# A change to a kernel

A Trainium2 kernel in Tile. Each change is traced through the code before it is run; then its result is given, and at the end why.

## The inputs

From the reference program:

~~~python
D_MODEL = 1024
BATCH = 1
SEQ = 256
DEPTH = 2
N_EVEN = (DEPTH + 1) // 2
N_ODD = DEPTH // 2
HEAD_DIM = 64
CONV_W = 3
A_W = D_MODEL // 2
B_W = D_MODEL - A_W
POOL_WINDOWS = (2, 4, 8, 16)
N_POOL = len(POOL_WINDOWS)
POOL_G = B_W // N_POOL
EV_IN_W = 3 * A_W + B_W
MIX_W = A_W + B_W
H_FOX = D_MODEL // (2 * HEAD_DIM)
H_MOBA = D_MODEL // (2 * HEAD_DIM)
H_ATT = H_FOX + H_MOBA
ATT_W = H_ATT * HEAD_DIM
OD_IN_W = 3 * ATT_W + H_FOX
ATTN_SCALE = HEAD_DIM ** -0.5
FOX_Q_BLOCK = 128
MOBA_BLOCK = 256
MOBA_TOPK = 3
MOBA_Q_CHUNK = 32
T5_BUCKETS = 32
T5_MAX_DIST = 128
FORGET_BIAS_INIT = 2.0
D_FF = 2816
RMS_EPS = 1e-6
GRID_W = 64
CTX_LEN = 256
N_MIXERS = 2
N_A = (DEPTH + 1) // 2
N_B = DEPTH // 2
MLA_HEADS = 8
QK_NOPE = 128
QK_ROPE = 64
V_DIM = 128
QK_DIM = QK_NOPE + QK_ROPE
Q_LORA = 384
KV_LORA = 256
ROPE_THETA = 10000.0
Q_BLOCK = 128
GM_CHUNK = 128
GM_GROUPS = 8
GM_HALF = 2 * D_MODEL
GM_GROUP_DIM = GM_HALF // GM_GROUPS
FFN_HIDDEN = 4 * D_MODEL
N_MOD = 6
def setup_inputs(seed=0):
    out = dict(first_inputs(seed))
    for name, value in second_inputs(seed + 1).items():
        if name != "x":
            out[name + "_2"] = value
    return out
def setup_inputs(seed=0):
    import zlib
    import numpy as np
    out = dict(_drawn_inputs(seed))
    spreads = {}
    factors = {'ffn_conv_b': 7.127,
     'ctx_2': 3.587,
     'norm_mix_g_2': 3.264,
     'mla_q_a_norm_2': 8.0,
     'mla_kv_a_norm_2': 8.0,
     'mla_q_norm_2': 8.0,
     'mla_k_norm_2': 8.0,
     'gm_ln_g_2': 5.544,
     'gm_ln_b_2': 24.295,
     'gm_bs_2': 5.722,
     'norm_ffn_g_2': 4.521}
    for name, (base, spread) in spreads.items():
        noise = np.random.default_rng([zlib.crc32(name.encode()), seed]).standard_normal(out[name].shape)
        drawn = base * np.exp(spread * noise) if base else spread * noise
        out[name] = jnp.asarray(drawn.astype(out[name].dtype))
    for name, factor in factors.items():
        out[name] = (out[name] * factor).astype(out[name].dtype)
    return out
~~~

## The kernel

This version passes the check below. Parts that the changes do not touch are left out, as marked.

~~~python
import math
from contextlib import ExitStack
import numpy as np
import concourse.bass as bass
import concourse.tile as tile
from concourse import mybir
from concourse._compat import with_exitstack
F32 = mybir.dt.float32
F32R = mybir.dt.float32r
AF = mybir.ActivationFunctionType
ALU = mybir.AluOpType
AX = mybir.AxisListType
P = 128
T = 256
D = 1024
KT = D // P
EPS = 1e-6
NFF = 22
BIG = 1e30
KEEP_LAST = 2
HOLD = 1
CTX_AT = 4
P_IN_W = 4
STATS_AT = (0, 1, 2, 0, 0, 0, 0, 0)
ROOT_AT = 4
POST_STATS_AT = (2, 4, 5)
U_AFTER = ((0, 1), (), (2, 3), (4, 5, 6, 7))
PLAN_POST, PLAN_MOD, PLAN_CTX = "ffff", "fffn", "faaa"
RESCALE_AT = (0, 0, 0, 0, 0, 0, 0, 1, 0, 1, 0, 2, 1, 2, 1)
OD_TAKE_Q = [0] * 7 + [1] * 4
OD_TAKE_PV = [0] * 8 + [1, 0, 0]
OD_TAKE_S = [0] * 8 + [1, 1, 0]
GM_TAKE = [0, 0] + [2] * 6
ADA_OD = [1, 1, 0, 1, 1, 2, 2, 1, 0, 0, 1]
ADA_MLA = [1, 0, 0, 0, 0, 0, 1, 1, 0]
ADA_GMV = [3, 3, 4, 3]
ADA_GM = [1, 1, 2, 1, 1, 0, 0, 0]
NPIECE = 394
EV_COL = {"b": 0, "c": 512, "v": 1024, "p": 1536}
def _lay_in(w, c0):
    return w[:, c0 : c0 + P].reshape(-1, P, P).transpose(1, 0, 2).reshape(P, -1)
def _lay_out(w, k):
    return w[k * P : (k + 1) * P, :]
def _lay_tm(w, kp, c0, n):
    return w[2 * kp * P : (2 * kp + 2) * P, c0 : c0 + n].reshape(2, P, n).transpose(1, 0, 2).reshape(P, 2 * n)
def _piece(i, label):
    kind, *a = label
    if kind == "ev_in":
        return _lay_in(i["ev_w_in"][0], EV_COL[a[0]] + a[1] * P)
    if kind == "ev_pool":
        return i["ev_pool_w"][0].transpose(1, 0, 2).reshape(P, 4 * P)
    if kind == "ev_out":
        return _lay_out(i["ev_w_out"][0], a[0])
    if kind == "ffn_in":
        return _lay_in(i["ffn_w_in"][a[0]], a[1] * NFF * P + a[2] * P)
    if kind == "ffn_out":
        return _lay_out(i["ffn_w_out"][a[0]], a[1])
    if kind == "od_v":
        return _lay_tm(i["od_w_in"][0], a[1], 2048 + a[0] * 512, 512)
    if kind == "od_in":
        return _lay_in(i["od_w_in"][0], a[0] * 1024 + a[1] * P)
    if kind == "od_f":
        w = np.zeros((P, 8, P), np.float32)
        w[:, :, :8] = i["od_w_in"][0][:, 3072:].reshape(8, P, 8).transpose(1, 0, 2)
        return w.reshape(P, 1024)
    if kind == "od_out":
        return _lay_out(i["od_w_out"][0], a[0])
    if kind == "kv_a":
        return _lay_in(i["mla_wkv_a_2"][0], a[0] * P)
    if kind == "kv_pe":
        w = np.zeros((P, 8, P), np.float32)
        w[:, :, :64] = i["mla_wkv_a_2"][0][:, 256:320].reshape(8, P, 64).transpose(1, 0, 2)
        return w.reshape(P, 1024)
    if kind == "q_a":
        return _lay_in(i["mla_wq_a_2"][0], a[0] * P)
    if kind == "q_pe":
        w = i["mla_wq_b_2"][0].reshape(3, P, 8, 192)[:, :, 4 * a[0] : 4 * a[0] + 4, 128:]
        return w.reshape(3, P, 2, P).transpose(1, 2, 0, 3).reshape(P, 768)
    if kind == "q_n":
        w = i["mla_wq_b_2"][0].reshape(3, P, 8, 192)[:, :, 2 * a[0] : 2 * a[0] + 2, :128]
        return w.transpose(1, 2, 0, 3).reshape(P, 768)
    if kind == "kv_b":
        w = i["mla_wkv_b_2"][0].reshape(2, P, 8, 256)[:, :, 2 * a[0] : 2 * a[0] + 2]
        return w.transpose(1, 2, 0, 3).reshape(P, 1024)
    if kind == "wo":
        return _lay_out(i["mla_wo_2"][0], a[0])
    if kind == "w1":
        return _lay_in(i["ffn_w1_2"][a[0]], a[1] * P)
    if kind == "w2":
        return _lay_out(i["ffn_w2_2"][a[0]], a[1])
    if kind == "gm_v":
        return _lay_tm(i["gm_w_in_2"][0], a[1], 2048 + a[0] * 512, 512)
    if kind == "gm_u":
        return _lay_in(i["gm_w_in_2"][0], a[0] * P)
    if kind == "gm_ws":
        return i["gm_ws_2"][0].transpose(2, 0, 1).reshape(P, 1024)
    if kind == "gm_out":
        return _lay_out(i["gm_w_out_2"][0], a[0])
    raise KeyError(kind)
_VEC = [
    ("mixg", 16), ("ffng", 16), ("fing", 8), ("evcw", 12), ("evps", 4), ("fcw", 132), ("fcb", 44),
# ... lines 102 to 104 left out
VOFF = {}
# ... lines 106 to 109 left out
NVEC = _o
# ... lines 111 to 128 left out
PERM = np.concatenate([np.arange(16, 32), np.arange(0, 16), np.arange(48, 64), np.arange(32, 48)])
SIGN = np.concatenate([-np.ones(16), np.ones(16), -np.ones(16), np.ones(16)])
def _rows(i):
    pe = i["mla_k_norm_2"][0, 128:]
    row = np.concatenate([pe, pe[PERM]])
    return np.broadcast_to(row[None], (P, row.size))
NROW = 64 + 64
_CONST = [
# ... lines 137 to 139 left out
COFF = {}
# ... lines 141 to 144 left out
NCONST = _o
NHELD = COFF["maskp"]
# ... lines 147 to 166 left out
    sel = np.zeros((P, 6), f)
# ... lines 168 to 189 left out
def kernel_body(ctx, tc, wst, ada, xin, cin, vec, rows, con, hot, relb, crows, bsin, out, labels):
    nc = tc.nc
    sb = ctx.enter_context(tc.tile_pool(name="sb", bufs=1))
    pp = ctx.enter_context(tc.tile_pool(name="pp", bufs=8, space=bass.MemoryType.PSUM))
    dp = ctx.enter_context(tc.tile_pool(name="dp", bufs=1, space=bass.MemoryType.DRAM))
    BUFS = {"raw": 4, "wh": 4, "wl": 4, "ada": 2, "f1": 5, "f2": 7, "r2": 8, "yq": 8, "b4": 11, "rb": 3, "s": 32}
    def tl(shape, tag, dt=F32, name=None):
        return sb.tile(shape, dt, tag=tag, name=f"{tag}_{len(labels)}_", bufs=BUFS[tag])
    def keep(shape, name, dt=F32):
        return sb.tile(shape, dt, tag=name, name=name, bufs=1)
    def bank(shape=(P, 512)):
        return pp.tile(list(shape), F32, tag="ps", name="ps")
    ACT, V, PE = nc.scalar, nc.vector, nc.tensor
    def small(n):
        return tl([P, n], "s")
    def rawf(ap):
        return ap.bitcast(F32)
    mark = [None]
    hold = [None, 0]
    def split(hi, lo, src):
        ACT.activation(hi, src, AF.Copy)
        V.tensor_sub(lo, src, rawf(hi))
        mark[0] = nc.cur_bb.bb.instructions[-1]
    def mm3(o, lh, ll, rh, rl, start, stop):
        PE.matmul(o, lh, rh, start=start, stop=False, skip_group_check=True)
        PE.matmul(o, lh, rl, start=False, stop=False, skip_group_check=True)
        PE.matmul(o, ll, rh, start=False, stop=stop, skip_group_check=True)
    class Weights:
        raw = None
        early = {}
        def ahead(self, labs, tag=None):
            for lab in labs:
                t = (None, None) if tag is None else (tl([P, 1024], tag, F32R), tl([P, 1024], tag, F32R))
                self.early[lab] = self.next(lab, 1024, *t)
        def next(self, label, n=1024, hi=None, lo=None):
            if label in self.early:
                return self.early.pop(label)
            i = len(labels)
            labels.append(label)
            if i % 2 == 0:
                self.raw = tl([P, 2048], "raw")
                nc.sync.dma_start(self.raw, wst[i // 2])
            src = self.raw[:, (i % 2) * 1024 : (i % 2) * 1024 + n]
            if hi is None:
                hi, lo = tl([P, n], "wh", F32R), tl([P, n], "wl", F32R)
            if isinstance(hi, list):
                for i, t in enumerate(hi):
                    split(t[:, 0, :], t[:, 1, :], src[:, i * 512 : (i + 1) * 512])
            elif hold[1] > 0:
                hold[1] -= 1
                with tc.issue_after(hold[0]):
                    split(hi, lo, src)
            else:
                split(hi, lo, src)
            return hi, lo
    W = Weights()
# ... lines 246 to 253 left out
    def vcol(name, j=0, n=1):
        o = VOFF[name] + j
        return vc[:, o : o + n]
    def cst(name):
        o = COFF[name]
        return cs[:, o : o + dict(_CONST)[name]]
    def table(name, n, tag):
        t = tl([P, n], tag)
        nc.sync.dma_start(t, con[:, COFF[name] : COFF[name] + n])
        return t
    ident, rot, sel, icnt = cst("ident"), cst("rot"), cst("sel"), cst("icnt")
    mhalf = keep([P, 16], "mhalf")
    V.memset(mhalf, -0.5)
# ... lines 267 to 269 left out
    def rsqrt(dst, src, scale, n):
        V.tensor_scalar(dst, src, scale, EPS, op0=ALU.mult, op1=ALU.add)
        nc.gpsimd.tensor_tensor(dst, dst, mhalf[:, :n], op=ALU.pow)
    def colstat(ps, sq, first, last, w=None):
        for b in range(2):
            PE.matmul(ps[:, 2 * b : 2 * b + 2], sq[:, b * P : (b + 1) * P], ones2 if w is None else w,
                      start=first and b == 0, stop=last, skip_group_check=True)
    def fold(sq, prev=None):
        nc.gpsimd.tensor_tensor(sq[:, 0, :], sq[:, 0, :], sq[:, 1, :], op=ALU.add)
        if prev is not None:
            nc.gpsimd.tensor_tensor(sq[:, 0, :], sq[:, 0, :], prev[:, 0, :], op=ALU.add)
    def note(x, q, sq, plan):
        if plan[q] == "a":
            fold(sq, x.late.pop()[0])
        elif plan[q] == "f":
            fold(sq)
        x.late.append((sq, 1 if plan[q] in "fa" else 2, 2 * q))
        x.fed = q
    def stats(x, w=None):
        if x.late:
            sq, n, m = x.late.pop(0)
            for e in range(n):
                colstat(x.ps, sq[:, e, :], x.n == 0, not x.late and x.fed == 3 and e == n - 1, w and w[:, m + e, :])
                x.n += 1
    def stat2(ps, i=0):
        return ps[:, 0:4].rearrange("p (b two) -> p b two", two=2)[:, :, i]
    def row_bcast(r, copy=True):
        ps = bank()
        for b in range(2):
            PE.matmul(ps[:, b * P : (b + 1) * P], r[:, b : b + 1].to_broadcast([P, P]), ident, start=True, stop=True)
        if not copy:
            return ps[:, :T]
        rb = tl([P, T], "rb")
        V.tensor_copy(rb, ps[:, :T])
        return rb
    def xtiles(full=False):
        t = keep([P, KT, T + 2], "xh", F32R), keep([P, KT, T + 2], "xl", F32R)
        return t if full else tuple(a[:, :, :T] for a in t)
    class PostNorm:
        def __init__(self, g, early=False):
            self.g, self.ps, self.n, self.early, self.late = g, None, 0, early, []
            self.plan = "fffn" if early else PLAN_POST
        def feed(self, q):
            if self.ps is None:
                self.ps = bank()
                self.xh, self.xl = xtiles()
            sq = tl([P, 2, T], "f2")
            ACT.activation(sq, h[:, 2 * q : 2 * q + 2, :], AF.Square)
            for e in range(2):
                m = 2 * q + e
                g = self.g[:, m : m + 1]
                if self.early:
                    V.tensor_scalar_mul(self.xh[:, m, :], h[:, m, :], g)
                else:
                    ACT.activation(self.xh[:, m, :], h[:, m, :], AF.Copy, scale=g)
                V.scalar_tensor_tensor(self.xl[:, m, :], h[:, m, :], g, rawf(self.xh[:, m, :]), op0=ALU.mult, op1=ALU.subtract)
            note(self, q, sq, self.plan)
        def stats(self):
            stats(self)
        def finish(self):
            while self.late:
                stats(self)
            self.r = small(2)
            rsqrt(self.r, stat2(self.ps), 1.0 / D, 2)
            self.rb = row_bcast(self.r)
    class ModNorm:
        def __init__(self, src, gs, sh, dst=None, pre=None):
            self.src, self.gs, self.sh, self.dst, self.pre = src, gs, sh, dst, pre
            self.ps, self.n, self.late, self.cols = None, 0, [], None
            self.plan = "nnnn" if pre is not None else PLAN_CTX if dst else PLAN_MOD
        def feed(self, q):
            if self.ps is None:
                self.ps = bank()
                self.gain = self.gs()
                if self.pre is not None:
                    self.cols = keep([P, KT, 2], "cols")
                    V.memset(self.cols, 1.0)
                    V.tensor_mul(self.cols[:, :, 1], self.pre, self.pre)
                    V.tensor_scalar_add(self.cols[:, :, 1], self.cols[:, :, 1], EPS)
                    g2 = small(8)
                    V.tensor_mul(g2, self.gain, self.pre)
                    self.gain = g2
                if self.dst is None:
                    self.uh, self.ul = xtiles(True)
                    self.xh, self.xl = self.uh[:, :, :T], self.ul[:, :, :T]
                    sh = self.sh.unsqueeze(2).to_broadcast([P, KT, 2])
                    split(self.uh[:, :, T:], self.ul[:, :, T:], sh)
                else:
                    self.xh, self.xl = self.dst
            sq = tl([P, 2, T], "f2")
            for e in range(2):
                ACT.activation(sq[:, e, :], self.src(2 * q + e), AF.Square)
            self.mark = nc.cur_bb.bb.instructions[-1]
            note(self, q, sq, self.plan)
            if self.dst is None:
                for m in U_AFTER[q]:
                    g = self.gain[:, m : m + 1]
                    ACT.activation(self.xh[:, m, :], self.src(m), AF.Copy, scale=g)
                    V.scalar_tensor_tensor(self.xl[:, m, :], self.src(m), g, rawf(self.xh[:, m, :]), op0=ALU.mult, op1=ALU.subtract)
        def stats(self):
            stats(self, self.cols)
        def root(self):
            while self.late:
                stats(self, self.cols)
            self.r = r = small(2)
            if self.pre is None:
                rsqrt(r, stat2(self.ps), 1.0 / D, 2)
            else:
                V.tensor_scalar(r, stat2(self.ps, 1), 1.0 / D, EPS * EPS, op0=ALU.mult, op1=ALU.add)
                nc.gpsimd.tensor_tensor(r, r, mhalf[:, :2], op=ALU.pow)
        def finish(self):
            self.rb = row_bcast(self.r, copy=False)
        def high(self, q):
            t = tl([P, 2, T], "f2")
            for e in range(2):
                m = 2 * q + e
                V.scalar_tensor_tensor(t[:, e, :], self.src(m), self.gain[:, m : m + 1], self.rb, op0=ALU.mult, op1=ALU.mult)
                ACT.activation(self.xh[:, m, :], t[:, e, :], AF.Identity, bias=self.sh[:, m : m + 1])
            return t
        def low(self, q, t):
            for e in range(2):
                m = 2 * q + e
                V.scalar_tensor_tensor(self.xl[:, m, :], t[:, e, :], self.sh[:, m : m + 1], rawf(self.xh[:, m, :]), op0=ALU.add, op1=ALU.subtract)
        def split(self):
            t = [self.high(q) for q in range(4)]
            hold[:] = nc.cur_bb.bb.instructions[-1], HOLD
            for q in range(4):
                self.low(q, t[q])
    def raw_pair(w, x, ahead=(), fill=None):
        pb = [bank(), bank()]
        for k in range(KT):
# ... lines 401 to 408 left out
            if k == ROOT_AT:
                x.root()
                x.finish()
        late = fill() if fill else ()
        rb = tl([P, T], "rb")
        ACT.activation(rb, x.rb, AF.Copy)
        x.split()
        for f in late:
            f()
        y, c = tl([P, 2, T], "f2"), small(2)
        for m in range(2):
            V.tensor_copy(c[:, m : m + 1], pb[m][:, T : T + 1])
            V.tensor_mul(y[:, m, :], pb[m][:, :T], rb)
        return y, c
    def in_pair(la, lb, x, w=None, hook=None, lo_last=False):
        ps = bank([P, 2, T])
        if w:
            for k in range(KT):
                if hook and k in POST_STATS_AT:
                    hook()
                s = slice(k * P, (k + 1) * P)
                for m in range(2):
                    if lo_last:
                        PE.matmul(ps[:, m, :], w[m][0][:, s], x.xh[:, k, :], start=k == 0 and m == 0, stop=False, skip_group_check=True)
                        PE.matmul(ps[:, m, :], w[m][1][:, s], x.xh[:, k, :], start=False, stop=False, skip_group_check=True)
                    else:
                        mm3(ps[:, m, :], w[m][0][:, s], w[m][1][:, s], x.xh[:, k, :], x.xl[:, k, :], k == 0 and m == 0, k == KT - 1)
            if lo_last:
                for k in range(KT):
                    s = slice(k * P, (k + 1) * P)
                    for m in range(2):
                        PE.matmul(ps[:, m, :], w[m][0][:, s], x.xl[:, k, :], start=False, stop=k == KT - 1, skip_group_check=True)
        else:
            for m, lab in enumerate((la, lb)):
                wh, wl = W.next(lab)
                for k in range(KT):
                    s = slice(k * P, (k + 1) * P)
                    mm3(ps[:, m, :], wh[:, s], wl[:, s], x.xh[:, k, :], x.xl[:, k, :], k == 0, k == KT - 1)
        return ps
    def tm_block(lab, c, x, w=(), hook=None):
        pb = [bank(), bank()]
        for kp in range(4):
            wh, wl = w[kp] if kp < len(w) else W.next((lab, c, kp))
            if hook and kp >= 1:
                hook()
            for b in range(2):
# ... lines 455 to 460 left out
    class Out:
        def __init__(self, label, ntiles, done, nxt=None):
            self.label, self.left, self.keep_last, self.done, self.nxt = label, ntiles, KEEP_LAST, done, nxt
            self.queue, self.acc, self.first = [], None, True
        def push(self, hi, lo, idx):
            self.queue.append((hi, lo, idx))
        def take(self, n=1):
            for _ in range(n):
                if self.queue and self.left > self.keep_last:
                    self._one()
        def _one(self):
            hi, lo, idx = self.queue.pop(0)
            if self.acc is None:
                self.acc = [bank([P, 2, T]) for _ in range(4)]
            wh, wl = W.next((*self.label, idx))
            for m in range(KT):
                s = slice(m * P, (m + 1) * P)
                mm3(self.acc[m // 2][:, m % 2, :], wh[:, s], wl[:, s], hi, lo, self.first and m % 2 == 0, False)
            self.first = False
            self.left -= 1
        def finish(self, ahead=(), more=()):
            W.ahead(more, "b4")
            while self.left > self.keep_last:
                self._one()
            w = [(W.next((*self.label, idx)), hi, lo) for hi, lo, idx in self.queue]
            ahead = [W.next(lab) for lab in ahead]
            for q in range(4):
                for m in (2 * q, 2 * q + 1):
                    s = slice(m * P, (m + 1) * P)
                    for i, ((wh, wl), hi, lo) in enumerate(w):
                        mm3(self.acc[q][:, m % 2, :], wh[:, s], wl[:, s], hi, lo, False, i == len(w) - 1)
                if self.nxt is not None and q == 3:
                    self.nxt.stats()
                self.done(q, self.acc[q])
                if self.nxt is not None:
                    self.nxt.feed(q)
            return ahead
    mod = [keep([P, 48], "mod0"), keep([P, 48], "mod1")]
    modc = keep([P, 16], "modc")
    def ada_steps():
        junk, ccrow = tl([P, 1024], "b4"), tl([P, 1024], "b4")
        nc.sync.dma_start(crow, crows[0].partition_broadcast(P))
        nc.sync.dma_start(ccrow, crows[1].partition_broadcast(P))
        ACT.activation(crow, crow, AF.Silu)
        ACT.activation(ccrow, ccrow, AF.Silu)
        for l in range(2):
            for c in range(48):
                raw = tl([P, 1024], "ada")
                nc.sync.dma_start(raw, ada[l, c])
                if l == 0 and c < 16:
                    V.tensor_tensor_reduce(junk, raw, ccrow, 1.0, 0.0, ALU.mult, ALU.add, modc[:, c : c + 1])
                    yield
                V.tensor_tensor_reduce(raw, raw, crow, 1.0, 0.0, ALU.mult, ALU.add, mod[l][:, c : c + 1])
                if c % 8 == 7:
                    g = slice(c - 7, c + 1)
                    b = vcol("adab", l * 48 + c - 7, 8)
                    if l == 0 and c < 16:
                        V.tensor_add(modc[:, g], modc[:, g], b)
                    V.tensor_add(mod[l][:, g], mod[l][:, g], b)
# ... lines 520 to 522 left out
    def ada_step(n=1):
        for _ in range(max(0, n)):
            if ada_n[0] < 112:
                with tc.issue_after(mark[0]):
                    next(ada_it)
                ada_n[0] += 1
    def mvec(t, s):
        return t[:, s * 8 : s * 8 + 8]
    def gain(g, t, s):
        def make():
            o = small(8)
            V.scalar_tensor_tensor(o, mvec(t, s), 1.0, g, op0=ALU.add, op1=ALU.mult)
            return o
        return make
    toep = []
    def make_toeplitz():
        ht = tl([32, 384], "f2")
        nc.sync.dma_start(ht, hot[:32])
        nc.sync.dma_start(rl, relb)
        nc.sync.dma_start(rw, rows)
        ps = bank()
        PE.matmul(ps[:8, :384], rl, ht, start=True, stop=True)
        mk = tl([8, 384], "f2")
        nc.sync.dma_start(mk, hot[32:40])
        tv = tl([8, 384], "f2")
        V.tensor_add(tv, ps[:8, :384], mk)
        scr = dp.tile([8, 512], F32, name="scr_t5")
        nc.sync.dma_start(scr[:, :384], tv)
        for i in range(2):
            t = tl([P, 4, T], "b4")
            src = bass.AP(tensor=scr.tensor, offset=scr.offset + i * 4 * 512, ap=[[1, P], [512, 4], [1, T]])
            nc.sync.dma_start(t, src)
            toep.append(t)
    def conv3(dst, src, w, bias=None):
        if bias is None:
            ACT.activation(dst, src, AF.Copy, scale=w[2])
        else:
            ACT.activation(dst, src, AF.Identity, scale=w[2], bias=bias)
        V.scalar_tensor_tensor(dst[:, 1:], src[:, : T - 1], w[1], dst[:, 1:], op0=ALU.mult, op1=ALU.add)
        V.scalar_tensor_tensor(dst[:, 2:], src[:, : T - 2], w[0], dst[:, 2:], op0=ALU.mult, op1=ALU.add)
    n0 = PostNorm(vcol("mixg", 0, 8), early=True)
    labels += [("ev_in", "c", 0), ("ev_in", "v", 0)]
    raw0 = tl([P, 2, 1024], "raw")
    w_first = [(tl([P, 1024], "wh", F32R), tl([P, 1024], "wl", F32R)) for _ in range(2)]
    for q in range(4):
        s = slice(2 * q * P, (2 * q + 2) * P)
        if q > 0:
            nc.sync.dma_start(h[:, 2 * q : 2 * q + 2, :], xin[:, 2 * q : 2 * q + 2, :])
        nc.sync.dma_start(raw0[:, :, s], wst[0].rearrange("p (m c) -> p m c", m=2)[:, :, s])
        for m in range(2):
            split(w_first[m][0][:, s], w_first[m][1][:, s], raw0[:, m, s])
        n0.feed(q)
    ps_first = in_pair(None, None, n0, w=w_first)
    ps_second = in_pair(("ev_in", "b", 0), ("ev_in", "p", 0), n0)
    nc.sync.dma_start(cs, con[:, :NHELD])
    for _ in range(4):
        n0.stats()
    ps_third = in_pair(("ev_in", "c", 1), ("ev_in", "v", 1), n0)
    n0.finish()
    ev_ahead = {("c", 0): ps_first, ("b", 0): ps_second, ("c", 1): ps_third}
    def ev_pair(a, b, j):
        return ev_ahead[a, j] if (a, j) in ev_ahead else in_pair(("ev_in", a, j), ("ev_in", b, j), n0)
    def resid(q, ps):
        V.tensor_add(h[:, 2 * q : 2 * q + 2, :], ps, h[:, 2 * q : 2 * q + 2, :])
    n1 = PostNorm(vcol("ffng", 0, 8))
    o = Out(("ev_out",), 8, resid, n1)
    pad = [tl([P, 16 + T], "f2") for _ in range(3)]
    for t in pad:
        V.memset(t[:, :16], 0.0)
    pwh, pwl = tl([P, 512], "b4", F32R), tl([P, 512], "b4", F32R)
    def ev_pool(j, pr):
        ps = bank()
        g = slice(j * P, (j + 1) * P)
        mm3(ps[:, :T], pwh[:, g], pwl[:, g], pr[:, 0, :], pr[:, 1, :], True, True)
        yr = tl([P, 2, T], "yq", F32R)
        sc = vcol("evps", j)
        ACT.activation(yr[:, 0, :], ps[:, :T], AF.Copy, scale=sc)
        V.scalar_tensor_tensor(yr[:, 1, :], ps[:, :T], sc, rawf(yr[:, 0, :]), op0=ALU.mult, op1=ALU.subtract)
        return yr
    rb2 = tl([P, T], "rb")
    V.tensor_mul(rb2, n0.rb, n0.rb)
    pools, late = [], []
    for j in range(4):
        ps = ev_pair("c", "v", j)
# ... lines 607 to 619 left out
        V.tensor_mul(y, y, cn)
        yr = tl([P, 2, T], "yq", F32R)
        split(yr[:, 0, :], yr[:, 1, :], y)
        o.push(yr[:, 0, :], yr[:, 1, :], j)
# ... lines 624 to 634 left out
        split(pr2[:, 0, :], pr2[:, 1, :], pv)
        late.append(pr2)
        if j > 0:
            pools.append(ev_pool(j - 1, late[j - 1]))
    o.take(2)
    pools.append(ev_pool(3, late[3]))
    for j in range(4):
        o.push(pools[j][:, 0, :], pools[j][:, 1, :], 4 + j)
    ahead = o.finish([("ffn_in", 0, 0, 0), ("ffn_in", 0, 1, 0)])
    def conv_ffn(l, x, nxt, each, first, after=(), more=()):
        o = Out(("ffn_out", l), NFF, resid, nxt)
        for j in range(NFF):
            if j == 0:
                ps = in_pair(None, None, x, first, x.stats)
                x.finish()
            else:
                ps = in_pair(("ffn_in", l, 0, j), ("ffn_in", l, 1, j), x)
            t = tl([P, 2, T], "f2")
            V.tensor_mul(t, ps, x.rb.unsqueeze(1).to_broadcast([P, 2, T]))
            a = tl([P, T], "f1")
            conv3(a, t[:, 0, :], [vcol("fcw", (l * 3 + i) * NFF + j) for i in range(3)], vcol("fcb", l * NFF + j))
            ACT.activation(a, a, AF.Silu)
            V.tensor_mul(a, a, t[:, 1, :])
            yr = tl([P, 2, T], "yq", F32R)
            split(yr[:, 0, :], yr[:, 1, :], a)
            o.push(yr[:, 0, :], yr[:, 1, :], j)
# ... lines 661 to 665 left out
    def each0(j):
        ada_step()
        if j == 10:
            make_toeplitz()
# ... lines 670 to 674 left out
    def od_v(c, w=(), hook=None):
        pb = tm_block("od_v", c, n2, w, hook)
        if hook:
            n2.finish()
        s = slice(c * 512, (c + 1) * 512)
        for b in range(2):
            ACT.activation(vh[b][:, s], pb[b], AF.Copy, scale=n2.r[:, b : b + 1])
            V.scalar_tensor_tensor(vl[b][:, s], pb[b], n2.r[:, b : b + 1], rawf(vh[b][:, s]), op0=ALU.mult, op1=ALU.subtract)
# ... lines 683 to 702 left out
    scr = dp.tile([8, T], F32, name="scr_f")
# ... lines 704 to 716 left out
    def od_bias(i):
        t = tl([P, 2, 384], "b4")
        for e in range(2):
            hd = 2 * i + e
            fr = frow[hd // 4][:, hd % 4, :]
            V.scalar_tensor_tensor(t[:, e, 0:P], fr[:, 0:P], fcol[:, hd : hd + 1], maskp[:, 0:P], op0=ALU.subtract, op1=ALU.add)
            V.scalar_tensor_tensor(t[:, e, P:], fr, fcol[:, 8 + hd : 9 + hd], maskp[:, P:], op0=ALU.subtract, op1=ALU.add)
        nbs.append(t)
    qk, att, aps, pts = {}, {}, {}, {}
    def half_in(ps, e, lab):
        wh, wl = W.next(lab)
        for k in range(KT):
            c = slice(k * P, (k + 1) * P)
            mm3(ps[:, e, :], wh[:, c], wl[:, c], n2.xh[:, k, :], n2.xl[:, k, :], k == 0, k == KT - 1)
    def od_q(m):
        aps[m] = bank([P, 2, T])
        half_in(aps[m], 0, ("od_in", 0, m))
    def od_k(m):
        ps = aps.pop(m)
        half_in(ps, 1, ("od_in", 1, m))
        t = tl([P, 2, T], "f2")
        V.tensor_mul(t, ps, rbx)
        th, tlo = tl([P, 2, T], "r2", F32R), tl([P, 2, T], "r2", F32R)
        ACT.activation(th, t, AF.Copy)
        nc.gpsimd.tensor_tensor(tlo, t, rawf(th), op=ALU.subtract)
        qk[m] = (th, tlo)
    def od_S(m):
        th, tlo = qk.pop(m)
        for e in range(2):
# ... lines 746 to 752 left out
            L = tl([P, 384], "f2")
# ... lines 754 to 769 left out
    def od_T(m):
        pa, pb = bank([P, 2, T]), bank([P, 2, P])
        for e in range(2):
            L = att.pop(2 * m + e)
            for i in range(2):
                PE.transpose(pa[:, e, i * P : (i + 1) * P], L[:, i * P : (i + 1) * P], ident)
            PE.transpose(pb[:, e, :], L[:, T:], ident)
        ah, al, b = [tl([P, 2, T], "r2", F32R) for _ in range(3)]
        split(ah, al, pa)
        b = b.rearrange("p i (e t) -> p i e t", e=2)
        split(b[:, 0], b[:, 1], pb)
        pts[m] = ah, al, b
    def od_PV(m):
        ps = bank([P, 2, T])
        c = slice(m * P, (m + 1) * P)
        ah, al, b = pts.pop(m)
        mm3(ps, vh[0][:, c], vl[0][:, c], ah, al, True, False)
        mm3(ps[:, :, P:], vh[1][:, c], vl[1][:, c], b[:, 0], b[:, 1], False, True)
        yr = tl([P, 2, T], "yq", F32R)
        for e in range(2):
            r = slice(64 * e, 64 * e + 64)
            split(yr[r, 0, :], yr[r, 1, :], ps[r, e, :])
        o.push(yr[:, 0, :], yr[:, 1, :], m)
# ... lines 793 to 814 left out
    def kv_latent(x, half, w=None):
        if w is None:
            ps = in_pair(("kv_a", 0), ("kv_a", 1), x)
        else:
            ps, c = raw_pair(w, x, [("q_a", 1), ("q_a", 2)])
            for m in range(2):
                V.tensor_scalar_add(ps[:, m, :], ps[:, m, :], c[:, m : m + 1])
        sq = tl([P, 2, T], "f2")
        ACT.activation(sq, ps, AF.Square)
        yield
        if w is None:
            wh, wl = W.next(("kv_pe",))
            pp_ = bank()
            for k in range(KT):
                c = slice(k * P, (k + 1) * P)
                mm3(pp_[:, :T], wh[:, c], wl[:, c], x.xh[:, k, :], x.xl[:, k, :], k == 0, k == KT - 1)
        else:
            pair = in_pair(None, None, x, [W.next(("kv_pe",)), W.next(("q_a", 0))], lo_last=True)
            pp_ = pair[:, 0, :]
            cx["q_a"] = pair[:, 1, :]
        pf = tl([64, T], "f1")
        V.tensor_copy(pf, pp_[:64, :T])
        yield
        st = bank()
        fold(sq)
        colstat(st, sq[:, 0, :], True, True)
        t = slice(half * T, (half + 1) * T)
        r = small(2)
        rsqrt(r, stat2(st), 1.0 / 256, 2)
        yield
        rb = row_bcast(r)
        cn = tl([P, 2, T], "f2")
        for j in range(2):
            V.scalar_tensor_tensor(cn[:, j, :], ps[:, j, :], vcol("kvan", j), rb, op0=ALU.mult, op1=ALU.mult)
        split(ckh[:, :, t], ckl[:, :, t], cn)
        ps = bank()
        for b in range(2):
            PE.transpose(ps[:, b * 64 : b * 64 + 64], pf[:, b * P : (b + 1) * P], ident[:64, :64])
        pe = tl([P, 2, 64], "f1")
        V.tensor_copy(pe, ps[:, 0:P].rearrange("p (b f) -> p b f", f=64))
        sq = tl([P, 2, 64], "f1")
        for b in range(2):
            ACT.activation(sq[:, b, :], pe[:, b, :], AF.Square, accum_out=sspe[:, 2 * half + b : 2 * half + b + 1])
        gk = rw[:, 0:64].unsqueeze(1).to_broadcast([P, 2, 64])
        dst = kpe[:, 2 * half : 2 * half + 2, :]
        V.tensor_mul(dst, pe, gk)
        if half == 1:
            cs_t = table("cost", 256, "f1").rearrange("p (i b f) -> p i b f", i=2, f=64)
            V.tensor_mul(dst, dst, cs_t[:, 0])
            gp = rw[:, 64:128].unsqueeze(1).to_broadcast([P, 2, 64])
            sg = tl([P, 2, 64], "f1")
            V.tensor_mul(sg, cs_t[:, 1], gp)
            rt = tl([P, 2, 64], "f1")
            for q in range(4):
                V.tensor_copy(rt[:, :, 16 * q : 16 * q + 16], pe[:, :, 16 * (q ^ 1) : 16 * (q ^ 1) + 16])
            V.tensor_mul(rt, rt, sg)
            V.tensor_add(dst, dst, rt)
# ... lines 872 to 883 left out
                def __init__(self, a):
                    self.a = a
                def __getitem__(self, key):
                    p, k, t = key
                    return self.a[k // 4][p, k % 4, t]
# ... lines 889 to 908 left out
    def gated(gm):
        def done(q, ps):
            for m in (2 * q, 2 * q + 1):
                V.scalar_tensor_tensor(h[:, m, :], ps[:, m % 2, :], gm[:, m : m + 1], h[:, m, :], op0=ALU.mult, op1=ALU.add)
        return done
    kvw, kvs, kvt, kpt, sm = {0: cx["kv_b"]}, {}, {}, {}, {}
    def kv_mm(hd, tp):
        a, e = hd // 2, hd % 2
        if a not in kvw:
            kvw[a] = W.next(("kv_b", a))
        if tp == 0:
            kvs[hd] = (tl([P, 2, 4, P], "b4", F32R), tl([P, 4, P], "f2"), small(4))
        wh, wl = kvw[a]
        vt, kf, ss = kvs[hd]
        junk = tl([P, 2, P], "f1")
        ps = bank([P, 2, T])
        for i in range(2):
            tb = 2 * tp + i
            t = slice(tb * P, (tb + 1) * P)
            for k in range(2):
                c = slice((2 * e + k) * T, (2 * e + k + 1) * T)
                mm3(ps[:, i, :], ckh[:, k, t], ckl[:, k, t], wh[:, c], wl[:, c], k == 0, k == 1)
        tt = slice(2 * tp, 2 * tp + 2)
        ACT.activation(kf[:, tt, :], ps[:, :, 0:P], AF.Copy)
        for i in range(2):
            tb = 2 * tp + i
            ACT.activation(junk[:, i, :], kf[:, tb, :], AF.Square, accum_out=ss[:, tb : tb + 1])
        split(vt[:, 0, tt, :], vt[:, 1, tt, :], ps[:, :, P:])
    cqh, cql = tl([P, 3, T], "b4", F32R), tl([P, 3, T], "b4", F32R)
    qa_sq, qst = [], []
    def q_a(j):
        if j == 0:
            ps = cx["q_a"]
        else:
            ps = bank()
            wh, wl = W.next(("q_a", j))
            for k in range(KT):
                s = slice(k * P, (k + 1) * P)
                mm3(ps[:, :T], wh[:, s], wl[:, s], m0.xh[:, k, :], m0.xl[:, k, :], k == 0, k == KT - 1)
        sq = tl([P, T], "f1")
        ACT.activation(sq, ps[:, :T], AF.Square)
        qa_sq.append(sq)
        g = vcol("qan", j)
        ACT.activation(cqh[:, j, :], ps[:, :T], AF.Copy, scale=g)
        V.scalar_tensor_tensor(cql[:, j, :], ps[:, :T], g, rawf(cqh[:, j, :]), op0=ALU.mult, op1=ALU.subtract)
    def q_a_stat(j):
        if j == 0:
            qst.append(bank())
        colstat(qst[0], qa_sq[j], j == 0, j == 2)
    lat1 = kv_latent(m0, 1, first)
    next(lat1)
    r1 = small(2)
    rsqrt(r1, stat2(m0.ps), 1.0 / D, 2)
    kv_mm(0, 0)
    kv_mm(1, 0)
    next(lat1)
    q_a(0)
    q_a(1)
    next(lat1)
    rb1 = row_bcast(r1)
    q_a_stat(0)
    next(lat1, None)
    q_a(2)
    q_a_stat(1)
    kv_mm(0, 1)
    q_a_stat(2)
    rc = small(2)
    rsqrt(rc, stat2(qst[0]), 1.0 / 384, 2)
    rc2 = small(2)
    V.scalar_tensor_tensor(rc2, rc, 1.0 / 192, rc, op0=ALU.mult, op1=ALU.mult)
    rcs = small(2)
    V.tensor_scalar_mul(rcs, rc, 192.0 ** -0.5)
    kv_mm(1, 1)
    n4 = ModNorm(lat, gain(vcol("nfg", 0, 8), mod[0], 4), mvec(mod[0], 3))
    o = Out(("wo",), 8, gated(mvec(mod[0], 2)), n4)
    qnh, qnl = xtiles()
    qph, qpl = tl([P, 4, T], "b4", F32R), tl([P, 4, T], "b4", F32R)
    qs = {}
    def q_mm(ps, w):
        wh, wl = w
        for m in range(2):
            for k in range(3):
                s = slice((m * 3 + k) * P, (m * 3 + k + 1) * P)
                mm3(ps[:, m, :], wh[:, s], wl[:, s], cqh[:, k, :], cql[:, k, :], k == 0, k == 2)
    def q_pe(a):
        ps = bank([P, 2, T])
        q_mm(ps, W.next(("q_pe", a), 768))
        sq = tl([P, 2, T], "f2")
        ACT.activation(sq, ps, AF.Square)
        g = tl([P, 2, T], "f2")
        ACT.activation(g, ps, AF.Copy, scale=vcol("qnp"))
        qs["p", a] = sq, g
    def q_rot(a):
        g = qs["p", a][1]
        rp = bank([P, 2, T])
        PE.matmul(rp, rot, g, start=True, stop=True)
        rt = tl([P, 2, T], "f2")
        V.tensor_mul(rt, rp, rope[:, T:].unsqueeze(1).to_broadcast([P, 2, T]))
        V.tensor_mul(g, g, rope[:, :T].unsqueeze(1).to_broadcast([P, 2, T]))
        V.tensor_add(g, g, rt)
        split(qph[:, 2 * a : 2 * a + 2, :], qpl[:, 2 * a : 2 * a + 2, :], g)
    def q_nope(a):
        ps = bank([P, 2, T])
        q_mm(ps, W.next(("q_n", a), 768))
        sq = tl([P, 2, T], "f2")
        ACT.activation(sq, ps, AF.Square)
        qs["n", a] = sq
        th, tlo = qnh[:, 2 * a : 2 * a + 2, :], qnl[:, 2 * a : 2 * a + 2, :]
        g = vcol("qnn")
        ACT.activation(th, ps, AF.Copy, scale=g)
        V.scalar_tensor_tensor(tlo, ps, g, rawf(th), op0=ALU.mult, op1=ALU.subtract)
    qsum = bank()
    def q_stat(kind, a):
        sq = qs.pop((kind, a))
        for i in range(2):
            x, m, cols = (sq[0][:, i, :], 2 * a + i, sel[:, 4:6]) if kind == "p" else (sq[:, i, :], a, sel[:, 2 * i : 2 * i + 2])
            for b in range(2):
                PE.matmul(qsum[:, 8 * b + 2 * m : 8 * b + 2 * m + 2], x[:, b * P : (b + 1) * P], cols,
                          start=kind == "p" and a == 0 and i == 0 and b == 0, stop=kind == "n" and i == 1, skip_group_check=True)
    fq = small(16)
    def q_scale():
        for b in range(2):
            V.tensor_scalar(fq[:, 8 * b : 8 * b + 8], qsum[:, 8 * b : 8 * b + 8], rc2[:, b : b + 1], EPS, op0=ALU.mult, op1=ALU.add)
        nc.gpsimd.tensor_tensor(fq, fq, mhalf, op=ALU.pow)
        for b in range(2):
            V.tensor_scalar_mul(fq[:, 8 * b : 8 * b + 8], fq[:, 8 * b : 8 * b + 8], rcs[:, b : b + 1])
    rks = {}
    def kv_root(hd):
        rks[hd] = rk = small(4)
        V.tensor_add(rk, kvs[hd][2], sspe)
        rsqrt(rk, rk, 1.0 / 192, 4)
    def kv_norm(hd):
        a, e = hd // 2, hd % 2
        vt, kf, ss = kvs[hd]
        rk = rks.pop(hd)
        V.tensor_mul(kf, kf, rk.unsqueeze(2).to_broadcast([P, 4, P]))
        if e == 0:
            sm[a] = tl([P, 4, P], "f2")
        V.tensor_mul(sm[a][:, :, 64 * e : 64 * e + 64], kpe, rk.unsqueeze(2).to_broadcast([P, 4, 64]))
    def kv_T(hd):
        a, e = hd // 2, hd % 2
        vt, kf, ss = kvs.pop(hd)
        ps = bank()
        for tb in range(4):
            PE.transpose(ps[:, tb * P : (tb + 1) * P], kf[:, tb, :], ident)
        kth, ktl = tl([P, 512], "r2", F32R), tl([P, 512], "r2", F32R)
        g = vcol("knn")
        ACT.activation(kth, ps, AF.Copy, scale=g)
        V.scalar_tensor_tensor(ktl, ps, g, rawf(kth), op0=ALU.mult, op1=ALU.subtract)
        kvt[hd] = (kth, ktl), vt
    def kpe_T(a):
        ps = bank()
        for tb in range(4):
            PE.transpose(ps[:, tb * P : (tb + 1) * P], sm[a][:, tb, :], ident)
        kpt[a] = tl([P, 2, 512], "b4", F32R)
        split(kpt[a][:, 0, :], kpt[a][:, 1, :], ps)
    def mla_S(hd):
# ... lines 1066 to 1071 left out
        for b in range(2):
            t = slice(b * P, (b + 1) * P)
            sc.append(bank())
            mm3(sc[b], qnh[:, hd, t], qnl[:, hd, t], kth, ktl, True, False)
        for b in range(2):
            t = slice(b * P, (b + 1) * P)
            ps = sc[b]
            mm3(ps, qph[r, a, t], qpl[r, a, t], pt[r, 0, :], pt[r, 1, :], False, True)
            f = fq[:, 8 * b + hd : 8 * b + hd + 1]
            st = small(2)
            V.tensor_reduce(st[:, 0:1], ps, AX.X, ALU.max, negate=True)
            V.tensor_mul(st[:, 0:1], st[:, 0:1], f)
            ACT.activation(pr[:, b, :], ps, AF.Exp, scale=f, bias=st[:, 0:1], accum_out=st[:, 1:2])
# ... lines 1085 to 1087 left out
    def mla_T(hd):
        ph, pl = [tl([P, 4, T], tag if hd < P_IN_W else "b4", F32R) for tag in ("wh", "wl")]
        pr = att.pop(hd)
        for b in range(2):
            ps = bank()
            for kb in range(4):
                PE.transpose(ps[:, kb * P : (kb + 1) * P], pr[:, b, kb * P : (kb + 1) * P], ident)
            src = ps.rearrange("p (a b) -> p a b", a=4)
            t = slice(b * P, (b + 1) * P)
            split(ph[:, :, t], pl[:, :, t], src)
        pts[hd] = (ph, pl)
    def mla_PV(hd):
        vt = kvt.pop(hd)[1]
        ps = bank()
        ph, pl = pts.pop(hd)
        for kb in range(4):
            mm3(ps[:, :T], vt[:, 0, kb, :], vt[:, 1, kb, :], ph[:, kb, :], pl[:, kb, :], kb == 0, kb == 3)
        yr = tl([P, 2, T], "yq", F32R)
        split(yr[:, 0, :], yr[:, 1, :], ps[:, :T])
        o.push(yr[:, 0, :], yr[:, 1, :], hd)
    rope = table("cosf", 512, "yq")
    hm = [0]
    def rescale(i):
        if i < len(RESCALE_AT):
            for _ in range(RESCALE_AT[i]):
                m = hm[0]
                hm[0] += 1
                with tc.issue_after(mark[0]):
                    V.scalar_tensor_tensor(h[:, m, :], h[:, m, :], vcol("fing", m), rb1, op0=ALU.mult, op1=ALU.mult)
    kv_root(0)
    q_pe(0)
    kv_root(1)
    q_pe(1)
    kv_norm(0)
    kv_norm(1)
    q_rot(0)
    rescale(0)
    q_stat("p", 0)
    q_nope(0)
    rescale(1)
    q_rot(1)
    rescale(2)
    q_stat("p", 1)
    q_nope(1)
    rescale(3)
    q_stat("n", 0)
    kv_T(0)
    q_nope(2)
    rescale(4)
    q_stat("n", 1)
    kv_T(1)
    kpe_T(0)
    q_nope(3)
    rescale(5)
    q_stat("n", 2)
    kv_mm(2, 0)
    rescale(6)
    q_stat("n", 3)
    q_scale()
    kv_mm(2, 1)
    rescale(7)
    kv_root(2)
    mla_S(0)
    rescale(8)
    kvw[2] = W.next(("kv_b", 2))
    kv_mm(3, 0)
    rescale(9)
    kv_mm(3, 1)
    rescale(10)
    kv_root(3)
    kv_norm(2)
    kv_norm(3)
    for hd in range(9):
        if hd + 1 < 8:
            mla_S(hd + 1)
        if hd >= 7:
            o.take()
        if hd >= 1:
            mla_PV(hd - 1)
        if hd + 3 < 8 and hd:
            kv_norm(hd + 3)
        if hd + 2 < 8:
            kv_T(hd + 2)
        if 5 <= hd < 8:
            o.take()
# ... lines 1173 to 1178 left out
        if hd == 1:
            kvw[3] = W.next(("kv_b", 3))
        if hd % 2 == 0 and hd < 6:
            kpe_T(hd // 2 + 1)
        ada_step(ADA_MLA[hd])
# ... lines 1184 to 1187 left out
    ahead = o.finish([("w1", 0, 0), ("w1", 0, 1)], [("w1", 0, 2), ("w1", 0, 3)])
    def sq_mlp(l, x, done, nxt, each, first, after=(), more=()):
        o = Out(("w2", l), 32, done, nxt)
        for j in range(16):
            if j == 0:
                r, c = raw_pair(first, x, [("w1", l, 4), ("w1", l, 5)])
                for m in range(2):
                    ACT.activation(r[:, m, :], r[:, m, :], AF.Relu, bias=c[:, m : m + 1])
            else:
                labs = ("w1", l, 2 * j), ("w1", l, 2 * j + 1)
                if j == 1:
                    ps = in_pair(None, None, x, [W.next(a) for a in labs], lo_last=True)
                else:
                    ps = in_pair(*labs, x)
                r = tl([P, 2, T], "f2")
                ACT.activation(r, ps, AF.Relu)
            V.tensor_mul(r, r, r)
            rh, rlo = tl([P, 2, T], "yq", F32R), tl([P, 2, T], "yq", F32R)
            split(rh, rlo, r)
            for i in range(2):
# ... lines 1208 to 1218 left out
    def each2(j):
        ada_step(2 if j < 15 else 80 - ada_n[0])
        if j == 14:
            W.next(("gm_ws",), 1024, ws)
    ahead = sq_mlp(0, n4, gated(mvec(mod[0], 5)), m1, each2, ahead, [("gm_u", 0), ("gm_u", 1)], [("gm_u", 2), ("gm_u", 3)])
    rsum = []
    def row_sums():
        rsum.append(tl([P, 1024], "b4"))
        late = []
        for i in range(2):
            ps = bank()
            c = slice(i * 512, (i + 1) * 512)
            PE.matmul(ps, ones_r, ws[i][:, 0, :], start=True, stop=False)
            PE.matmul(ps, ones_r, ws[i][:, 1, :], start=False, stop=True)
            late.append(lambda d=rsum[0][:, c], ps=ps: ACT.activation(d, ps, AF.Copy))
        return late
    n5 = ModNorm(lat, gain(vcol("nfg", 8, 8), mod[1], 4), mvec(mod[1], 3))
    o = Out(("gm_out",), 16, gated(mvec(mod[1], 2)), n5)
    ug = {}
    def gm_u(g, w=None):
        if w:
            ug[g], c = raw_pair(w, m1, [("gm_v", 0, 0), ("gm_v", 0, 1)], fill=row_sums)
            for m in range(2):
                ACT.activation(ug[g][:, m, :], ug[g][:, m, :], AF.Gelu, bias=c[:, m : m + 1])
            return
        labs = ("gm_u", 2 * g), ("gm_u", 2 * g + 1)
        ps = in_pair(None, None, m1, [W.next(a) for a in labs], lo_last=True) if g == 1 else in_pair(*labs, m1)
        ug[g] = tl([P, 2, T], "f2")
        ACT.activation(ug[g], ps, AF.Gelu)
# ... lines 1248 to 1266 left out
    def gm_ln(i):
        for b in range(2):
            V.tensor_scalar(vg[b][i], vg[b][i], mvs[b][:, 0:1], mvs[b][:, 2:3], op0=ALU.subtract, op1=ALU.mult)
            hi, lo = tl([P, 1024], "b4", F32R), tl([P, 1024], "b4", F32R)
            split(hi, lo, vg[b][i])
            vn[b, i] = (hi, lo)
# ... lines 1273 to 1310 left out
    def last(q, ps):
        for m in (2 * q, 2 * q + 1):
            V.scalar_tensor_tensor(h[:, m, :], ps[:, m % 2, :], gf[:, m : m + 1], h[:, m, :], op0=ALU.mult, op1=ALU.add)
        nc.sync.dma_start(out[:, 2 * q : 2 * q + 2, :], h[:, 2 * q : 2 * q + 2, :])
    sq_mlp(1, n5, last, None, lambda j: ada_step(), ahead)
_SHAPES = [
# ... lines 1317 to 1320 left out
def build(nc, tctx):
    args = [nc.dram_tensor(n, s, F32, kind="ExternalInput").ap() for n, s in _SHAPES]
    args.append(nc.dram_tensor("out", (P, KT, T), F32, kind="ExternalOutput").ap())
    labels = []
    with tctx(nc) as tc:
        kernel_body(tc, *args, labels)
    assert (len(labels) + 1) // 2 * 2 == NPIECE, len(labels)
    return labels
# ... lines 1329 to 1357 left out
~~~

## The check

Each version is built for the chip and then run in the instruction-level simulator with its race detector on. The run must end, and the outputs must be finite and agree with the reference within bounds. A version can fail by a data race, a semaphore race, a deadlock, NaN or inf, wrong values, a read of memory that it has not written, or a refusal by the build. The simulator fills memory that was never written with NaN and refuses most reads of bytes that still belong to an earlier tile. Tile gives a tile its slot at its first write; tiles of one tag take their slots in the order in which the code first writes them, while other ready work may be reordered; a deadlock over slots is found when the kernel is built.

## Change 1, to the kernel above

~~~diff
--- before.py
+++ after.py
@@ -25,7 +25,7 @@
 ROOT_AT = 4
 POST_STATS_AT = (2, 4, 5)
 U_AFTER = ((0, 1), (), (2, 3), (4, 5, 6, 7))
-PLAN_POST, PLAN_MOD, PLAN_CTX = "ffff", "fffn", "faaa"
+PLAN_POST, PLAN_MOD, PLAN_CTX = "faaf", "faan", "faaa"
 RESCALE_AT = (0, 0, 0, 0, 0, 0, 0, 1, 0, 1, 0, 2, 1, 2, 1)
 OD_TAKE_Q = [0] * 7 + [1] * 4
 OD_TAKE_PV = [0] * 8 + [1, 0, 0]
@@ -308,7 +308,7 @@
     class PostNorm:
         def __init__(self, g, early=False):
             self.g, self.ps, self.n, self.early, self.late = g, None, 0, early, []
-            self.plan = "fffn" if early else PLAN_POST
+            self.plan = PLAN_POST
         def feed(self, q):
             if self.ps is None:
                 self.ps = bank()
@@ -489,7 +489,7 @@
                     s = slice(m * P, (m + 1) * P)
                     for i, ((wh, wl), hi, lo) in enumerate(w):
                         mm3(self.acc[q][:, m % 2, :], wh[:, s], wl[:, s], hi, lo, False, i == len(w) - 1)
-                if self.nxt is not None and q == 3:
+                if self.nxt is not None and len(self.nxt.late) > 2:
                     self.nxt.stats()
                 self.done(q, self.acc[q])
                 if self.nxt is not None:
@@ -575,7 +575,7 @@
     ps_first = in_pair(None, None, n0, w=w_first)
     ps_second = in_pair(("ev_in", "b", 0), ("ev_in", "p", 0), n0)
     nc.sync.dma_start(cs, con[:, :NHELD])
-    for _ in range(4):
+    for _ in range(2):
         n0.stats()
     ps_third = in_pair(("ev_in", "c", 1), ("ev_in", "v", 1), n0)
     n0.finish()
@@ -947,14 +947,15 @@
                 mm3(ps[:, :T], wh[:, s], wl[:, s], m0.xh[:, k, :], m0.xl[:, k, :], k == 0, k == KT - 1)
         sq = tl([P, T], "f1")
         ACT.activation(sq, ps[:, :T], AF.Square)
+        if qa_sq:
+            nc.gpsimd.tensor_tensor(sq, sq, qa_sq.pop(), op=ALU.add)
         qa_sq.append(sq)
         g = vcol("qan", j)
         ACT.activation(cqh[:, j, :], ps[:, :T], AF.Copy, scale=g)
         V.scalar_tensor_tensor(cql[:, j, :], ps[:, :T], g, rawf(cqh[:, j, :]), op0=ALU.mult, op1=ALU.subtract)
-    def q_a_stat(j):
-        if j == 0:
-            qst.append(bank())
-        colstat(qst[0], qa_sq[j], j == 0, j == 2)
+    def q_a_stat():
+        qst.append(bank())
+        colstat(qst[0], qa_sq[0], True, True)
     lat1 = kv_latent(m0, 1, first)
     next(lat1)
     r1 = small(2)
@@ -966,12 +967,10 @@
     q_a(1)
     next(lat1)
     rb1 = row_bcast(r1)
-    q_a_stat(0)
     next(lat1, None)
     q_a(2)
-    q_a_stat(1)
     kv_mm(0, 1)
-    q_a_stat(2)
+    q_a_stat()
     rc = small(2)
     rsqrt(rc, stat2(qst[0]), 1.0 / 384, 2)
     rc2 = small(2)
@@ -995,7 +994,7 @@
         q_mm(ps, W.next(("q_pe", a), 768))
         sq = tl([P, 2, T], "f2")
         ACT.activation(sq, ps, AF.Square)
-        g = tl([P, 2, T], "f2")
+        g = tl([P, 2, T], "yq")
         ACT.activation(g, ps, AF.Copy, scale=vcol("qnp"))
         qs["p", a] = sq, g
     def q_rot(a):
@@ -1012,19 +1011,21 @@
         q_mm(ps, W.next(("q_n", a), 768))
         sq = tl([P, 2, T], "f2")
         ACT.activation(sq, ps, AF.Square)
+        for e in range(2):
+            r = slice(64 * e, 64 * e + 64)
+            nc.gpsimd.tensor_tensor(sq[r, e, :], sq[r, e, :], qs["p", a // 2][0][r, a % 2, :], op=ALU.add)
         qs["n", a] = sq
         th, tlo = qnh[:, 2 * a : 2 * a + 2, :], qnl[:, 2 * a : 2 * a + 2, :]
         g = vcol("qnn")
         ACT.activation(th, ps, AF.Copy, scale=g)
         V.scalar_tensor_tensor(tlo, ps, g, rawf(th), op0=ALU.mult, op1=ALU.subtract)
     qsum = bank()
-    def q_stat(kind, a):
-        sq = qs.pop((kind, a))
+    def q_stat(a):
+        sq = qs.pop(("n", a))
         for i in range(2):
-            x, m, cols = (sq[0][:, i, :], 2 * a + i, sel[:, 4:6]) if kind == "p" else (sq[:, i, :], a, sel[:, 2 * i : 2 * i + 2])
             for b in range(2):
-                PE.matmul(qsum[:, 8 * b + 2 * m : 8 * b + 2 * m + 2], x[:, b * P : (b + 1) * P], cols,
-                          start=kind == "p" and a == 0 and i == 0 and b == 0, stop=kind == "n" and i == 1, skip_group_check=True)
+                PE.matmul(qsum[:, 8 * b + 2 * a : 8 * b + 2 * a + 2], sq[:, i, b * P : (b + 1) * P], sel[:, 2 * i : 2 * i + 2],
+                          start=a == 0 and i == 0 and b == 0, stop=i == 1, skip_group_check=True)
     fq = small(16)
     def q_scale():
         for b in range(2):
@@ -1122,27 +1123,25 @@
     kv_norm(1)
     q_rot(0)
     rescale(0)
-    q_stat("p", 0)
     q_nope(0)
     rescale(1)
     q_rot(1)
     rescale(2)
-    q_stat("p", 1)
     q_nope(1)
     rescale(3)
-    q_stat("n", 0)
+    q_stat(0)
     kv_T(0)
     q_nope(2)
     rescale(4)
-    q_stat("n", 1)
+    q_stat(1)
     kv_T(1)
     kpe_T(0)
     q_nope(3)
     rescale(5)
-    q_stat("n", 2)
+    q_stat(2)
     kv_mm(2, 0)
     rescale(6)
-    q_stat("n", 3)
+    q_stat(3)
     q_scale()
     kv_mm(2, 1)
     rescale(7)
~~~

### Trace

1. The diff, hunk by hunk.
 - H1: `PLAN_POST` "ffff" becomes "faaf" and `PLAN_MOD` "fffn" becomes "faan". This decides how many square tiles (tag f2) wait in `late`, and adds GpSimd adds.
 - H2: the early PostNorm uses `PLAN_POST` too.
 - H3: `Out.finish` calls `nxt.stats()` when `len(late) > 2` instead of at q == 3. It touches the statistics bank.
 - H4: `n0.stats()` runs 2 times, not 4.
 - H5: `q_a` adds the previous square tile (f1) on GpSimd; `q_a_stat` becomes one call on one fresh bank.
 - H6: its three call sites become one, after `kv_mm(0, 1)`.
 - H7: the `g` of `q_pe` moves from f2 to yq.
 - H8: `q_nope` adds the rope squares into the nope squares by half partitions; `q_stat(a)` only does the nope form on `qsum`.
 - H9: the "p" calls go, four `q_stat` calls remain.

2. H1 for PostNorm, by hand with "faaf".
 - q=0: `fold(sq)`, late = [(sq0,1,0)].
 - q=1: `fold(sq, x.late.pop()[0])` makes sq1[:,0] = sq1 halves + sq0[:,0]; late = [(sq1,1,2)].
 - q=2: late = [(sq2,1,4)], which carries tiles 0..5.
 - q=3: 'f', late = [(sq2,1,4),(sq3,1,6)], fed = 3.
 All eight tiles are counted once. Could `pop()` meet an empty list or a tile already counted? That needs a `stats()` between feeds. In `finish` the test `len(self.nxt.late) > 2` sees lengths 0, 1, 1, 1 and never fires; the n0 loop contains only `n0.feed(q)`. It cannot happen.

3. ModNorm with "faan": after q=3 late = [(sq2,1,4),(sq3,2,6)]. `stats` then issues one `colstat` and two. The start flag is `x.n == 0` on the first only; stop requires `not x.late and x.fed == 3 and e == n - 1`, true on the third. The weight argument is None without `pre`, so `ones2` serves. With `pre` the plan is "nnnn": lengths before q = 0..3 are 0, 1, 2, 3, so `stats()` fires at q=3 exactly as it did before. "faaa" leaves a single entry; the length test never fires there either.

4. Are all entries drained before the sums are read? n0: two calls, two entries, then `n0.finish()`, which also has `while self.late`. In `conv_ffn` the hook runs at `POST_STATS_AT` (2, 4, 5): two do work, the third falls through `if x.late`. `od_v` gives the hook to `tm_block`, whose `kp >= 1` allows three calls, followed by `n2.finish()`. ModNorm's `root` has its own while. The first statistics write now comes later, after the accumulator of q=3 is complete; the bank takes its slot at that write, when the `resid` reads can free the four accumulator banks without needing it. PSUM is not squeezed.

5. Pool legality of the new folds: operands are F32 SBUF tiles `[P, T]` on equal partitions, no PSUM. Two consecutive Pool adds on sq work on the same partitions, so each Q7 core reads what it wrote itself; the Trainium skill's GPSIMD page warns only of reads of another core's partitions. prev was written by the Pool fold of the preceding feed, again in its own partitions.

6. H5/H6. `qa_sq`: j=0 appends sq0; j=1 pops sq0, sq1 += sq0, appends; j=2 gives the total. `qa_sq[0]` is the sum of three. It is called after `q_a(2)`. `colstat(..., True, True)`: b=0 has start and clears the bank's bits, b=1 writes columns 2:4 without start onto clear bits and overwrites. Right per the skill's PSUM page. `stat2` reads columns 0 and 2, both written.

7. Could f1 (5 slots) lock? First writes in order: pf, sq0, sq1, pe, the square of pe, cs_t, sg, rt, then sq2. sq1 now lives until the add in `q_a(2)`, which needs sq2 written. When rt is first written, live are sq1, pe, cs_t, sg, which makes four; the pe square is released after its `accum_out` activations, sq0 after the add of `q_a(1)`, pf after its transposes. rt gets a slot. sq2 needs cs_t or sg or rt to leave; these depend on Vector work alone. No loop through sq2, and the old code held sq1 just as long.

8. H7. Does `g` fit yq? It is `[P, 2, T]` F32, 2048 bytes per partition, the size of the largest other yq tiles, and `rope = table("cosf", 512, "yq")` is already F32 in that tag. During `q_pe`/`q_rot` yq holds rope, g0, g1: three of eight, the earlier FFN tiles having been consumed by their Out. The PE reads `rot` and `g`, both F32, as before. By the time `mla_PV` writes its first yr, `q_rot(1)` is coded long before and does not wait on it.

9. H8, values. `q_pe` weights: heads 4a..4a+3 with 64 rope dims, reshaped to 2 tiles of 128, so tile m holds heads 4a+2m on partitions 0..63 and 4a+2m+1 on 64..127. `q_nope(a)` holds heads 2a and 2a+1 in index e. The add takes `qs["p", a // 2][0][r, a % 2, :]`: a=0 → tile 0 of p0, heads 0, 1; a=1 → tile 1 of p0, heads 2, 3; a=3 → tile 1 of p1, heads 6, 7. With r = 64e.. it takes head 2a+e into `sq[r, e, :]`. That matches. The old p form used pair m = 2a+i, the same pairing, and both squares come from unscaled PSUM values. The contents of `sel` are in left-out lines; the old use of `sel[:, 2i : 2i+2]` on whole nope tiles means a sum over all partitions into column i, and the old sum of both kinds implies equal weights.

10. Operands of that add: 64 partitions from 0 or 64, same start for all three, SBUF, F32. Writers: `q_pe(0)`, `q_pe(1)` run before any `q_nope`. The `("p", a)` entry is never popped; does that hold the slot? A release hangs on the tile's accessors, and the old `qa_sq` list also kept its tiles while f1 went round. The key is present for `q_rot(1)`, coded after `q_nope(0)`.

11. `qsum` flags: start only at a=0, i=0, b=0, which clears the bank. (i=0, b=1) overwrites columns 8:10; i=1 adds at 0:2 and 8:10. a=3 overwrites 6:8 and 14:16 at i=0, then adds. All 16 columns are written before `q_scale`. Later groups rely on clear bits with disjoint columns, the idiom the skill allows.

12. f2 (7 slots) with the longer lives of p0, p1. First writes: kf0, kf1, p0, p1, sm0 (5 live), rt0 (6), n0 (7). rt1 needs a slot: rt0 leaves after the `V.tensor_add` of `q_rot(0)`, which waits on nothing newer. n1 needs one: live are kf0, kf1, p0, p1, sm0, n0, rt1; rt1 leaves after `q_rot(1)`'s add, whose input g1 is in yq and rp in PSUM. n1 then releases p0, `q_stat(0)` releases n0, so n2 has room; `kv_T(0)`, `kv_T(1)`, `kpe_T(0)` free three more before n3 and kf2. The earlier y, sq and cn of `kv_latent` end with the split of cn. Tight at seven, but each wait ends in older work. `mla_S` is partly left out, but comes after this peak.

13. Weighing: each dropped statistics call has its term folded in elsewhere, keys and order hold, and the tags close without a cycle. The riskiest new access is the half-partition add in `q_nope` with p0 and p1 living on in f2; `g = tl([P, 2, T], "yq")` closes its slot count and `a // 2`, `a % 2` its indices. The forecast is a pass; what remains is f2 at exactly seven slots.

Verdict before the run: it passes the check (chance of passing: 88 in 100).

### Result

The version passed the check. It also gave the right result on a Trainium2 chip.

## Why change 1 passed

A near version deadlocked:

~~~text
DeadlockException: Deadlock detected!
Tile f2_202__7834 (needed by I-7835, InstTensorTensor from kernel.py::1005) is waiting for a slot of tag 'f2' of pool 'sb' (bufs=7); all of that tag's slots are held by f2_200__7506, f2_200__7528, f2_201__7792, f2_201__7794, f2_202__7823, f2_202__7825, f2_202__7828.
Tile raw_217__9068 (needed by I-9069, InstDMACopy from kernel.py::231) is waiting for a slot of tag 'raw' of pool 'sb' (bufs=4); all of that tag's slots are held by raw_209__8375, raw_211__8786, raw_213__8923, raw_215__9016.
If the tiles on a line above must be live at the same time, raise bufs= for their tag or give some of them another tag.
[cut]
~~~

From that version to this one:

~~~diff
--- before.py
+++ after.py
@@ -995,5 +995,5 @@
         sq = tl([P, 2, T], "f2")
         ACT.activation(sq, ps, AF.Square)
-        g = tl([P, 2, T], "f2")
+        g = tl([P, 2, T], "yq")
         ACT.activation(g, ps, AF.Copy, scale=vcol("qnp"))
         qs["p", a] = sq, g
~~~

The deciding place is tag f2, with 7 slots, at the first write of `rt` in `q_rot(0)`.

With `g = tl([P, 2, T], "yq")`, kf0, kf1, both rope-square tiles and `sm[0]` hold five slots, so `rt` is the sixth. It is released by the add in `q_rot(0)`, and later f2 tiles wait only on older work.

The near version kept `g` in f2, so both `g` tiles brought the count to seven. The message agrees: seven holders, and f2_202__7834 needed by an InstTensorTensor, likely `V.tensor_mul(rt, rp, ...)`. Matching the label counts, the holders are likely kf0 and kf1 (200), square and `g` of `q_pe(0)` (201), and square and `g` of `q_pe(1)` with `sm[0]` (202).

No holder could leave. `g` is rotated only after `rt` is written. The first rope square is now read by the adds of `q_nope(0)` and `q_nope(1)`, whose own f2 tiles come after `rt`; the second is read by those of `q_nope(2)` and `q_nope(3)`. kf0, kf1 and `sm[0]` are last read by `kv_T` and `kpe_T`, whose banks are first written after `qsum`, and `q_stat(0)` first writes `qsum` from the first nope square. The waiting raw tile is likely a knock-on.

The kernel before the change also kept `g` in f2. There `q_stat("p", 0)` read the first rope square without needing a new f2 tile, so it likely freed the slot. The rule is Tile's first-write order within a tag, as the check states it; the message shows its effect.

The trace in hindsight. The forecast was right. Step 12 decided it: five live, `rt` sixth, first nope square seventh; that recounts correctly, and step 8 gives three of eight for yq. Neither recounted with `g` still in f2, the case the near run shows.

Step 7 is false in "sq2 needs cs_t or sg or rt to leave": pe, the fifth holder, can leave too, its last printed read being the copies into `rt`. It is also false in "the old code held sq1 just as long": there `q_a_stat(1)` read sq1 without needing sq2, while now the last reader of sq1 is the add into sq2. Its list of f1 writes leaves out the `junk` tiles of `kv_mm`, which only their own activations touch.

Step 9 leaned on `sel`, whose contents are left out, inferring equal weights from old use; step 4 leaned on partly printed `tm_block` and `conv_ffn`. The passing run settles both for these inputs, and the slot doubt of steps 12 and 13.

To carry over. When a change makes a tile's last reader one that first needs a new tile of the same tag, recount that tag's live tiles at each first write between the two, and check that some holder can leave without a later tile of the tag.
